# A change to a kernel

A Trainium2 kernel in Tile. Each change is traced through the code before it is run; then its result is given, and at the end why.

## The inputs

From the reference program:

~~~python
D_MODEL = 1024
BATCH = 1
SEQ = 256
DEPTH = 2
N_MIXERS = 2
N_REC_LAYERS = (DEPTH + 1) // 2
N_ATT_LAYERS = DEPTH // 2
EPS = 1e-6
D_RNN = D_MODEL
RG_BLOCKS = 4
RG_BW = D_RNN // RG_BLOCKS
CONV_W = 4
RG_C = 8.0
H_ATT = 16
D_QK = 64
D_V = 64
D_LAT = 128
H_IDX = 8
D_IDX = 64
TOPK_MAX = 256
Q_BLOCK = 128
ATT_SCALE = D_QK ** -0.5
IDX_W_SCALE = (H_IDX ** -0.5) * (D_IDX ** -0.5)
ATT_IN_SPLITS = [H_ATT * D_QK,
                 H_ATT * D_QK + D_LAT,
                 H_ATT * D_QK + D_LAT + H_IDX * D_IDX,
                 H_ATT * D_QK + D_LAT + H_IDX * D_IDX + D_IDX]
ATT_IN_DIM = ATT_IN_SPLITS[-1] + H_IDX
NUM_BUCKETS = 32
MAX_DISTANCE = 128
MAX_EXACT = NUM_BUCKETS // 2
D_FF = 4 * D_MODEL
DEPTH_2 = 1
GRID_W = 64
CTX_LEN = 256
D_BRANCH = D_MODEL // 2
NA_HEAD_DIM = 64
NA_HEADS = D_BRANCH // NA_HEAD_DIM
WIN_ROWS = 8
WIN_COLS = 16
Q_COLS = 16
BAND_COLS = min(Q_COLS + WIN_COLS, GRID_W)
SHORT_CONV_W = 3
CONF_CONV_W = 31
N_BRANCH = 3
NEG_INF = -1e30
def setup_inputs(seed=0):
    out = dict(first_inputs(seed))
    for name, value in second_inputs(seed + 1).items():
        if name != "x":
            out[name + "_2"] = value
    return out
def setup_inputs(seed=0):
    import zlib
    import numpy as np
    out = dict(_drawn_inputs(seed))
    spreads = {}
    factors = {'rec_b_a': 8.0,
     'rec_b_x': 8.0,
     'att_kv_norm_g': 7.488,
     'ctx_2': 2.742,
     'q_norm_g_2': 8.0,
     'k_norm_g_2': 8.0,
     'rpb_2': 52.912,
     'conv_conf_b_2': 8.0,
     'ln_conf_g_2': 5.851,
     'ln_conf_b_2': 25.811}
    for name, (base, spread) in spreads.items():
        noise = np.random.default_rng([zlib.crc32(name.encode()), seed]).standard_normal(out[name].shape)
        drawn = base * np.exp(spread * noise) if base else spread * noise
        out[name] = __import__('jax').numpy.asarray(drawn.astype(out[name].dtype))
    for name, factor in factors.items():
        out[name] = (out[name] * factor).astype(out[name].dtype)
    return out
~~~

## The kernel

This version passes the check below. Parts that the changes do not touch are left out, as marked.

~~~python
import math
from contextlib import ExitStack
import numpy as np
import concourse.bass as bass
import concourse.tile as tile
from concourse import mybir
from concourse._compat import with_exitstack
F32 = mybir.dt.float32
F32R = mybir.dt.float32r
BF = mybir.dt.bfloat16
AF = mybir.ActivationFunctionType
ALU = mybir.AluOpType
# ... lines 13 to 16 left out
P = 128
S = 256
# ... lines 19 to 30 left out
LOWEST = -3e38
# ... lines 32 to 76 left out
def _layout(i):
    i = {k: np.asarray(v) for k, v in i.items()}
# ... lines 79 to 95 left out
    a["vecs"] = np.concatenate([v[n] for n, _ in VEC_SPEC], axis=1)
# ... lines 97 to 112 left out
    a["w_att_ukv"] = st([i["att_w_uk"][0].transpose(2, 0, 1).reshape(P, D),
# ... lines 114 to 134 left out
    a["rpb"] = rp.reshape(8, 960)[:, ::-1]
    return {k: np.ascontiguousarray(x) for k, x in a.items()}
class _Ctx:
    pass
def _tile_stack(ctx, tc, ins, out):
    nc = tc.nc
    K = _Ctx()
# ... lines 142 to 148 stand in the diff
    act = ctx.enter_context(tc.tile_pool(name="act", bufs=1))
    sm = ctx.enter_context(tc.tile_pool(name="sm", bufs=4))
    psum = ctx.enter_context(tc.tile_pool(name="psum", bufs=4, space=PSUM))
    dram = ctx.enter_context(tc.tile_pool(name="dram", bufs=1, space=DRAM))
    def behind(later, earlier):
        tc.add_manual_dep(later.ins, earlier.ins.name,
                          mybir.DependencyInfo(mybir.DependencyClass.Sync, mybir.DependencyReason.DATA),
                          reason="load order")
    def ps(name, tag="ps"):
        return psum.tile([P, 512], F32, name=name, tag=tag)
# ... lines 159 to 170 left out
    def warm(n):
        for _ in range(n):
# ... lines 173 to 187 left out
    def wt_part(raw, hi, lo, src, sl):
        nc.sync.dma_start(raw[:, sl], src[:, sl])
        a = nc.scalar.activation(hi[:, sl], raw[:, sl], AF.Copy)
        wt.last = (nc.gpsimd if K.pool else nc.vector).tensor_sub(lo[:, sl], raw[:, sl], hi[:, sl].bitcast(F32))
        if K.pin:
            pin(a)
            pin(wt.last)
    def wt(src, k):
        raw, hi, lo = wt_tiles()
        wt_part(raw, hi, lo, src, slice(0, CH))
        return [h.rearrange("p (k c) -> p k c", k=k) for h in (hi, lo)]
    def mm3(o, w, x, first, last):
# ... lines 200 to 202 left out
        nc.tensor.matmul(o, wl, xh, start=False, stop=last)
    def prod_a(o, c, xT, nk=KT, k0=0, col=0):
        for k in range(nk):
            mm3(o, [h[:, k0 + k, col * P:(col + 1) * P] for h in c], xT[k], k == 0, k == nk - 1)
    def pair_a(b, src, j0, xT):
        for j in range(2):
            prod_a(b[:, j * S:(j + 1) * S], wt(src[j0 + j], KT), xT)
    def prod_b(o, c, k, half, xk, t, first, last):
        mm3(o, [h[:, t * P:(t + 1) * P] for h in xk], [h[:, k, half * 512:(half + 1) * 512] for h in c],
            first, last)
    def prod_rows(acc, src, k0, xk, first, last, order, late=False):
        c = [wt(src[k0 + k], 1) for k in range(2)]
        if late:
            for xi in range(2):
                for h, t in order:
                    for k in range(2):
                        for n, w in enumerate(c[k][:2 - xi]):
                            nc.tensor.matmul(acc[t][h], xk[k][xi][:, t * P:(t + 1) * P],
                                             w[:, 0, h * 512:(h + 1) * 512],
                                             start=first and xi + k + n == 0, stop=last and xi == 1 and k == 1)
            return
        for h, t in order:
            for k in range(2):
                prod_b(acc[t][h], c[k], 0, h, xk[k], t, first and k == 0, last and k == 1)
# ... lines 227 to 235 left out
    def tail_rows(acc, src, parts):
        c = [(wt(src[k0 + k], 1), xk[k]) for k0, xk in parts for k in range(2)]
# ... lines 238 to 240 left out
        K.tail = tail_chunks(acc, c, 1)
# ... lines 242 to 244 left out
        K.tail = K.tail[n:] if n else []
# ... lines 246 to 248 left out
    def rms_stat(src, scratch_name, power=neg_half, n=D):
        sq = sm.tile([P, D], F32, name="sq", tag="sq", bufs=1)
        s = sm.tile([P, 1], F32, name="ssq")
        nc.scalar.activation(sq[:, :n], src, AF.Square, accum_out=s)
        m = sm.tile([P, 1], F32, name="ms")
        nc.vector.tensor_scalar(m, s, 1.0 / n, EPS, op0=ALU.mult, op1=ALU.add)
        r = sm.tile([P, 1], F32, name="rstd")
        rms_stat.last = nc.gpsimd.tensor_tensor(r, m, power, op=ALU.pow)
        return r
    def transposed(src, gname, order, w_next, mid, end):
# ... lines 259 to 262 left out
        def turn(t, half):
            b = banks[t, half] = ps("xT_ps")
            for i in range(4):
                k = 4 * half + i
                m = turned(b[:, i * P:(i + 1) * P], src[t][:, k * P:(k + 1) * P])
                if i == 0:
                    pin(m)
# ... lines 270 to 326 left out
        for pr in range(KT // 2):
# ... lines 328 to 334 left out
        for pr, b in enumerate(banks):
# ... lines 336 to 355 left out
    def add_to_x(t, h):
        acc, scale = K.sums
# ... lines 358 to 366 left out
    def rec_layer():
        with tc.tile_pool(name="rec", bufs=2) as rp, tc.tile_pool(name="rec1", bufs=1) as r1:
            xT, first = transposed_first(xt, "mix0", ins["w_rec_in"][0], r1)
            def gate_constants():
# ... lines 371 to 388 left out
                s2 = r1.tile([P, 8], F32, name="sp_s2")
# ... lines 390 to 407 left out
            def phase1(n):
# ... lines 409 to 424 left out
                for j in range(2):
                    ct = 2 * n + j
                    nc.scalar.activation(xc[:, j], xr[:, j], AF.Identity, scale=vec("cw", 24 + ct),
                                         bias=vec("cb", ct))
# ... lines 429 to 443 left out
            def phase2(n):
# ... lines 445 to 457 left out
                for j in range(2):
                    ct = 2 * n + j
                    nc.scalar.activation(thr[:, j], pb[0][:, j * S:(j + 1) * S], AF.Tanh, scale=0.5,
                                         bias=hb[:, ct:ct + 1])
                    nc.scalar.activation(thi[:, j], pb[1][:, j * S:(j + 1) * S], AF.Tanh, scale=0.5,
                                         bias=hb[:, 8 + ct:9 + ct])
                    nc.scalar.activation(a[:, j], thr[:, j], AF.Exp, scale=sp4n[:, ct:ct + 1],
                                         bias=sp4n[:, ct:ct + 1])
                    nc.scalar.activation(tt[:, j], thr[:, j], AF.Tanh, scale=sp4[:, ct:ct + 1],
                                         bias=sp4[:, ct:ct + 1])
# ... lines 468 to 472 left out
                st["last"] = nc.vector.scalar_tensor_tensor(v[:, n], asq, 1.0, tt, op0=ALU.add, op1=ALU.mult)
# ... lines 474 to 516 left out
    def mlp(l, mt, hook):
        order = (1, 0) if l else (0, 1)
        w_up = ins[f"w_up{l}"]
        K.pin = True
        ws = [wt(w_up[0], KT)]
# ... lines 522 to 530 left out
        def up_early(xT):
            first.append(ps("up_ps"))
            up_half(xT, [len(first) - 1], range(4))
        xT = transposed(xt, f"mlp{l}", order, lambda: ws.append(wt(w_up[1], KT)), up_early, up_early)
        up_half(xT, range(2), range(4, KT))
        ws += [wt(w_up[2 + i], KT) for i in range(2)]
        K.pin = False
        sc = []
        for t in range(2):
# ... lines 540 to 542 left out
            sc.append(r2)
        acc = accs()
        def up(g):
# ... lines 546 to 551 left out
            if 0 < g < 15:
                b = ps("up_ps")
                for j in range(2):
                    prod_a(b[:, cols[j]], ws[2 + j] if g == 1 else wt(w_up[2 * g + j], KT), xT)
                K.last = nc.scalar.activation(r, b, AF.Relu)
                square(slice(0, 2 * S))
                return hi, lo
            for j in range(2):
                b = first[j] if g == 0 else ps("up_ps")
                if g:
                    prod_a(b[:, :S], wt(w_up[2 * g + j], KT), xT)
                K.last = nc.scalar.activation(r[:, cols[j]], b[:, :S], AF.Relu)
# ... lines 564 to 571 left out
        prev = None
        for g in range(16):
            cur = up(g)
            hook(g)
            if prev is not None and g < 15:
                down(g - 1, prev)
            if g < 15:
                prev = cur
        tail_rows(acc, ins[f"w_down{l}"], [(2 * g, [[m[:, k * S:(k + 1) * S] for m in hT] for k in range(2)])
                                          for g, hT in ((14, prev), (15, cur))])
        K.sums = acc, sc
    def att_layer():
        with tc.tile_pool(name="att", bufs=1) as a1, tc.tile_pool(name="att2", bufs=2) as a2:
            att_body(a1, a2)
    def att_body(a1, a2):
        K.pin = True
        c = [wt(ins["w_att_in"][0], 4)]
        cki = []
        def cki_rows(xT):
            if not cki:
                cki.append(ps("cki_ps"))
            t = len(cki) - 1
            o = cki[0][:, t * S:(t + 1) * S]
            for i in range(2):
                for k in range(KT):
                    xk = xT[k][i][:, t * P:(t + 1) * P]
                    for n, h in enumerate(c[k // 4][:2 - i]):
                        nc.tensor.matmul(o, xk, h[:, k % 4, :], start=i + k + n == 0, stop=i == 1 and k == KT - 1)
            cki.append(t)
        xT = transposed(xt, "mix1", (0, 1), lambda: c.append(wt(ins["w_att_in"][1], 4)), cki_rows, cki_rows)
        wq = [wt(ins["w_att_in"][2 + i], KT) for i in range(2)]
# ... lines 603 to 614 stand in the diff
        nc.vector.tensor_scalar(low[:, P:], noncausal, LOWEST, None, op0=ALU.mult)
        wis = []
        rB = row_bcast(rs, "rB")
        rB2 = rB[:, None, :].to_broadcast([P, 2, S])
        cks = []
        for t in range(2):
            v = a1.tile([P, 200], F32, name=f"cki{t}")
# ... lines 622 to 627 left out
            wis.append(w)
            cn = a2.tile([P, P], F32, name="cn")
            nc.vector.tensor_scalar(cn, v[:, :P], rc, None, op0=ALU.mult)
            cks.append((kk.rearrange("p a b -> p (a b)"), cn))
        K.pin = True
        wq += [wt(ins["w_att_in"][4 + i], KT) for i in range(2)]
        qiT = []
        def qi_pair(j, between=lambda: None):
            b = ps("qi_ps")
# ... lines 637 to 642 left out
            qiT.extend([q[:, 0], q[:, 1]])
        qi_pair(0)
        cT_ps = ps("cT_ps")
        def turn_c():
            for i in range(2):
                for t in range(2):
                    o = (1 - i) * S + t * P
                    m = turned(cT_ps[:, o:o + P], cks[t][i])
                    if i == 0 and t == 0:
                        tc.keep_in_program_order(m)
        kiT = a1.tile([P, S], F32, name="kiT")
        cTh = a1.tile([P, S], F32R, name="cTh")
# ... lines 655 to 663 stand in the diff
            pin(nc.scalar.activation(cTh, cT_ps[:, :S], AF.Copy, scale=vec("kvg")))
            pin(nc.vector.scalar_tensor_tensor(cTl, cT_ps[:, :S], vec("kvg"), cTh.bitcast(F32),
                                               op0=ALU.mult, op1=ALU.subtract))
            next_q()
        uk = wt(ins["w_att_ukv"][0], 1)
        qi_pair(1, turned_c)
        next_q()
        kT = []
        def k_part(j):
            b = ps("k_ps")
            for i in range(2):
                col = (2 * j + i) * P
                mm3(b[:, i * S:(i + 1) * S], [h[:, 0, col:col + P] for h in uk], (cTh, cTl), True, True)
            k = a1.tile([P, 2, S], F32, name=f"kT{j}")
            nc.scalar.activation(k.rearrange("p a b -> p (a b)"), b, AF.Copy)
            kT.extend([k[:, 0], k[:, 1]])
        vt = [a1.tile([P, D], F32, name=f"v{t}") for t in range(2)]
        def v_part(h):
            for t in range(2):
                b = ps("v_ps")
                mm3(b, [m[:, t * P:(t + 1) * P] for m in (cTh, cTl)],
                    [m[:, 0, h * 512:(h + 1) * 512] for m in uv], True, True)
                nc.scalar.activation(vt[t][:, h * 512:(h + 1) * 512], b, AF.Copy)
        for j in range(2):
            k_part(j)
        msk = []
        def scores(t):
            nk = P * (t + 1)
            sc = [a1.tile([P, nk], F32, name=f"score{t}_{i}") for i in range(2)]
            prev = low[:, S - nk:]
            hb = 512 // nk
            parts = []
            for g in range(8 // hb):
                b = ps("sc_ps")
                par, base = g % 2, (g // 2) * 2 * hb
                hl = [base + par + 2 * j for j in range(hb)]
                o = par * 64
                for j, h in enumerate(hl):
                    nc.tensor.matmul(b[:, j * nk:(j + 1) * nk], qiT[h // 2][o:o + 64, t * P:(t + 1) * P],
# ... lines 703 to 714 stand in the diff
                pin(nc.vector.max(out=mx, in_=sc[rd % 2]))
                pin(nc.vector.match_replace(out=sc[(rd + 1) % 2], in_to_replace=mx, in_values=sc[rd % 2],
                                            imm_value=TAKEN))
                yield
            m = a1.tile([P, nk], F32, name=f"msk{t}")
            if t:
                pin(nc.vector.tensor_scalar(m[:, :P], sc[0][:, :P], TAKEN_CUT, NEG, op0=ALU.is_gt, op1=ALU.mult))
            dg = a2.tile([P, P], F32, name="dg")
            pin(nc.vector.scalar_tensor_tensor(dg, sc[0][:, nk - P:], TAKEN_CUT, noncausal,
                                               op0=ALU.is_gt, op1=ALU.max))
            pin(nc.vector.tensor_scalar(m[:, nk - P:], dg, NEG, None, op0=ALU.mult))
            msk.append(m)
        qT = []
        def q_half(i):
            if i == len(qw):
                next_q()
            if i % 2 == 0:
                q_half.b = ps("q_ps", "acc")
            b = q_half.b
            j = i % 2
            prod_a(b[:, j * S:(j + 1) * S], qw[i], xT)
            if j:
                q = a1.tile([P, 2, S], F32, name=f"qT{i // 2}")
                m = nc.vector.scalar_tensor_tensor(q, b.rearrange("p (j s) -> p j s", j=2), 0.125, rB2,
                                                   op0=ALU.mult, op1=ALU.mult)
                if K.pin:
                    pin(m)
                qT.extend([q[:, 0], q[:, 1]])
        oTh = [a1.tile([P, 4, S], F32R, name=f"oT_hi{hf}") for hf in range(2)]
        oTl = [a1.tile([P, 4, S], F32R, name=f"oT_lo{hf}") for hf in range(2)]
        class Group:
            def __init__(self, hf, t):
                self.hf, self.t, self.o, self.left = hf, t, None, None
                self.den = a2.tile([P, 8], F32, name="den")
        def soft(gr, it0):
            hf, t = gr.hf, gr.t
            nk = P * (t + 1)
            hb = 512 // nk
            base = it0 * hb
            got = []
            for par in range(2):
                mb = a2.tile([P, hb, nk], F32, name="l_mb", tag="l_mb", bufs=4)
                a = tz[:, 8 * hf + base + par, :nk]
                nc.vector.tensor_tensor(mb, bass.AP(tensor=a.tensor, offset=a.offset + nk - 1,
                                                    ap=[a.ap[0], [2 * S, hb], [-1, nk]]),
                                        msk[t][:, None, :].to_broadcast([P, hb, nk]), op=ALU.add)
                got.append((ps("l_ps"), mb, [base + par + 2 * j for j in range(hb)]))
            for j in range(hb):
                for par in range(2):
                    o = 64 * par
                    b, _, hl = got[par]
                    hp = 4 * hf + hl[j] // 2
                    nc.tensor.matmul(b[:, j * nk:(j + 1) * nk], qT[hp][o:o + 64, t * P:(t + 1) * P],
                                     kT[hp][o:o + 64, :nk], start=True, stop=True)
            outs = []
            for b, mb, hl in got:
                mx = a2.tile([P, 4], F32, name="l_mx", bufs=4)
                sl = a2.tile([P, hb, nk], F32, name="l_s", tag="l_s", bufs=4)
                for j, h in enumerate(hl):
                    nc.vector.tensor_tensor_reduce(out=sl[:, j], in0=b[:, j * nk:(j + 1) * nk], in1=mb[:, j],
                                                   op0=ALU.add, op1=ALU.max, scale=1.0, scalar=LOWEST,
                                                   accum_out=mx[:, j:j + 1])
                nm = a2.tile([P, 4], F32, name="l_nm", bufs=4)
                nc.vector.tensor_scalar(nm[:, :hb], mx[:, :hb], -1.0, None, op0=ALU.mult)
                for j, h in enumerate(hl):
                    nc.scalar.activation(sl[:, j], sl[:, j], AF.Exp, bias=nm[:, j:j + 1],
                                         accum_out=gr.den[:, h:h + 1])
                outs.append((sl, hl))
            return outs
        def turn(gr, it, sl, hl):
            t = gr.t
            nk = P * (t + 1)
            pp = ps("pT_ps")
            for j in range(len(hl)):
                for kt in range(t + 1):
                    turned(pp[:, j * nk + kt * P:j * nk + (kt + 1) * P],
                           sl[:, j, kt * P:(kt + 1) * P])
            pT = a2.tile([P, len(hl), nk], F32, name="pT", tag="pT", bufs=3)
            with tc.high_priority(offset=QOFF):
                if it % 2:
                    nc.scalar.activation(pT.rearrange("p a b -> p (a b)"), pp, AF.Copy)
                else:
                    nc.vector.tensor_copy(pT.rearrange("p a b -> p (a b)"), pp)
            return pT
        def weigh(gr, it, sl, hl, pT):
            hf, t = gr.hf, gr.t
            if gr.o is None:
                gr.o = ps("o_ps")
            for j, h in enumerate(hl):
                c = hf * 512 + h * 64
                for kt in range(t + 1):
                    m = nc.tensor.matmul(gr.o[:, h * 64:(h + 1) * 64], pT[:, j, kt * P:(kt + 1) * P],
                                         vt[kt][:, c:c + 64], start=kt == 0, stop=kt == t)
                    if j == 0 and kt == 0:
                        tc.keep_in_program_order(m)
            gr.left -= 1
            if gr.left == 0:
                rd = a2.tile([P, 8], F32, name="rden")
                nc.vector.reciprocal(rd, gr.den)
                ob = a2.tile([P, 8, 64], F32, name="o_sb")
                nc.vector.tensor_mul(ob, gr.o.rearrange("p (h d) -> p h d", h=8),
                                     rd[:, :, None].to_broadcast([P, 8, 64]))
                gr.ob = ob
                done.append(gr)
        done = []
        def finish():
            while done:
                gr = done.pop(0)
                hf, t = gr.hf, gr.t
                oT_ps = ps("oT_ps")
                for j in range(4):
                    m = turned(oT_ps[:, j * P:(j + 1) * P],
                               gr.ob[:, 2 * j:2 * j + 2].rearrange("p h d -> p (h d)"))
# ... lines 828 to 833 left out
        def out_step(g, h, t):
            if not accl:
                accl.append(accs())
            if g not in oc:
                oc[g] = [wt(ins["w_att_o"][2 * g + k], 1) for k in range(2)]
            for k in range(2):
                kk = 2 * (g % 2) + k
                prod_b(accl[0][t][h], oc[g][k], 0, h, [m[g // 2][:, kk] for m in (oTh, oTl)], t,
                       g == 0 and k == 0, g == 3 and k == 1)
        def units(*fs):
            return [lambda f=f, a=a: f(*a) for f, *a in fs]
# ... lines 845 to 900 stand in the diff
        out_step(3, 1, 1)
        K.tail = tail_chunks(accl[0], [(oc[g][k], [m[1][:, 2 * (g % 2) + k] for m in (oTh, oTl)])
                                       for g in (2, 3) for k in range(2)], 0)
        K.sums = accl[0], None
    def t5_bias_rows(const):
        rb = const.tile([NBKT, 16], F32, name="rel_bias")
# ... lines 907 to 909 left out
        b = ps("t5_ps")
# ... lines 911 to 917 left out
    def ada_start():
        cond = vec("cond", 0, 16)
        th = sm.tile([P, 16], F32, name="silu_t", bufs=1)
        behind(nc.scalar.activation(th, cond, AF.Tanh, scale=0.5), wt.last)
        nc.vector.scalar_tensor_tensor(th, th, 1.0, cond, op0=ALU.add, op1=ALU.mult)
        nc.vector.tensor_scalar(th, th, 0.5, None, op0=ALU.mult)
        ada.update(sc=th, ad=const.tile([P, 16, 2], F32, name="ada"))
    def ada_steps(pool):
        rows = []
        yield
        for n in range(2):
            c = pool.tile([P, D], F32, name=f"ada_c{n}", bufs=1)
            behind(nc.gpsimd.dma_start(c, ins["crow"][n].to_broadcast([P, D])), K.last)
            th = pool.tile([P, D], F32, name="ada_t", bufs=1)
            behind(nc.scalar.activation(th, c, AF.Tanh, scale=0.5), K.last)
            nc.vector.scalar_tensor_tensor(c, th, 1.0, c, op0=ALU.add, op1=ALU.mult)
            rows.append(c)
        yield
        dot = pool.tile([P, 16, 2], F32, name="ada_dot", bufs=1)
        for j in range(16):
            raw = raw_tile(ins["w_adaT"][j])
            for n in range(2):
                with tc.high_priority(offset=-DOT):
                    nc.vector.tensor_tensor_reduce(out=th, in0=raw, in1=rows[n], op0=ALU.mult, op1=ALU.add,
                                                   scale=1.0, scalar=0.0, accum_out=dot[:, j, n:n + 1])
            if j < 15:
                yield
        nc.vector.scalar_tensor_tensor(ada["ad"], dot, 0.5, vec("bada", 0, 16)[:, :, None].to_broadcast([P, 16, 2]),
                                       op0=ALU.mult, op1=ALU.add)
        yield
    def gate_steps(b1):
# ... lines 949 to 952 left out
        for k in range(KT):
            yield
            nc.vector.scalar_tensor_tensor(acc, raw_tile(ins["w_adag"][k]), ada["sc"][:, 2 * k:2 * k + 1], acc,
                                           op0=ALU.mult, op1=ALU.add)
    def ada_vectors():
        ad = ada["ad"]
        mod = []
        for n in range(2):
            g = const.tile([P, 8], F32, name=f"mod_g{n}")
            nc.vector.scalar_tensor_tensor(g, ad[:, 8:16, n], 1.0, vec("ng", 0, 8), op0=ALU.add, op1=ALU.mult)
            sh = const.tile([P, 8], F32, name=f"mod_s{n}")
            nc.vector.tensor_copy(sh, ad[:, 0:8, n])
            mod.append((g, sh))
        return mod
    def modulated(src, mod, tiles, scratch):
        out_t = []
        for _ in modulated_steps(src, mod, tiles, scratch, out_t):
            pass
        return out_t
    def modulated_steps(src, mod, tiles, scratch, out_t):
        g, sh = mod
        for pr in range(KT // 2):
            b = ps("mT_ps")
            hi, lo = tiles(pr)
            f = scratch.tile([P, 2, S], F32, name="mod_f", tag="s2", bufs=8)
            for j in range(2):
                k = 2 * pr + j
                for t in range(2):
                    turned(b[:, j * S + t * P:j * S + (t + 1) * P], src[t][:, k * P:(k + 1) * P])
            for j in range(2):
                k = 2 * pr + j
                nc.scalar.activation(f[:, j], b[:, j * S:(j + 1) * S], AF.Identity, scale=g[:, k:k + 1],
                                     bias=sh[:, k:k + 1])
# ... lines 986 to 989 left out
    def block2_early(b1, b2, early):
        mod = ada_vectors()
        fgB = b1.tile([P, D], F32, name="fg_row", tag="yT_hi2")
        behind(nc.sync.dma_start(fgB, ins["fgrow"].to_broadcast([P, D])), K.last)
        win = b1.tile([P, 64], F32, name="win")
        behind(nc.sync.dma_start(win, ins["win"]), K.last)
# ... lines 996 to 998 left out
        for rl in range(2):
            behind(nc.sync.dma_start(nb[rl * 64:(rl + 1) * 64, :8 * NBH],
                                     bass.AP(tensor=rp.tensor, offset=rp.offset + 241 + rl * 64,
                                             ap=[[1, 64], [960, 8], [1, NBH]])), K.last)
        nc.vector.memset(nb[:, 8 * NBH:], 0.0)
        for q in range(4):
            sl = nb[:, q * 768:(q + 1) * 768].rearrange("p (a b) -> p a b", b=64)
            nc.vector.tensor_tensor(sl, sl, win[:, None, :].to_broadcast([P, 12, 64]), op=ALU.add)
        def nb_ap(t, h):
            o = h * NBH + 2 * t * 64
            a = nb[:, o:o + S]
            return bass.AP(tensor=a.tensor, offset=a.offset + S - 1,
                           ap=[a.ap[0], [8 * NBH - o, 2], [-1, S]])
        cx = []
        K.cx = []
# ... lines 1014 to 1026 left out
    def block2(b1, b2, early):
        hcT, nb_ap, win, fgB, shared, mod = early
# ... lines 1029 to 1068 left out
        def turn_mod(t):
            g, sh = mod[0]
            xm = K.cx[t][0]
            for half in range(2):
# ... lines 1073 to 1079 left out
                for i in range(4):
                    k = 4 * half + i
                    pin(nc.scalar.activation(f[:, i], b[:, i * P:(i + 1) * P], AF.Identity, scale=g[:, k:k + 1],
                                             bias=sh[:, k:k + 1]))
# ... lines 1084 to 1090 left out
        K.pin = True
# ... lines 1092 to 1098 left out
        K.pin = False
        for r in range(2):
            ctx_rows(r)()
        K.pin = True
# ... lines 1103 to 1112 left out
        K.pin = False
# ... lines 1114 to 1116 left out
            th = b2.tile(list(src.shape), F32, name=name, tag="s1", bufs=6)
# ... lines 1118 to 1120 left out
        def pair(src, i, ws=None):
            b = ps("z_ps", "acc")
            if ws is None:
# ... lines 1124 to 1142 left out
        def head_stat(b):
            sq = b2.tile([P, 8, 64], F32, name="hn_sq", tag="s2", bufs=8)
            nc.scalar.activation(sq.rearrange("p h d -> p (h d)"), b, AF.Square)
            s = b2.tile([P, 8], F32, name="hn_s")
            nc.vector.reduce_sum(s, sq, axis=AX.X)
            nc.vector.tensor_scalar(s, s, 1.0 / 64, EPS, op0=ALU.mult, op1=ALU.add)
            r = b2.tile([P, 8], F32, name="hn_r")
            nc.gpsimd.tensor_tensor(r, s, neg_half.to_broadcast([P, 8]), op=ALU.pow)
            return b, r
        def head_scale(br, dst, t, gcol):
            b, r = br
            n = b2.tile([P, 8, 64], F32, name="hn_n", tag="s2", bufs=8)
            with tc.issue_after(wt.last.ins):
                nc.vector.tensor_mul(n, b.rearrange("p (h d) -> p h d", h=8), r[:, :, None].to_broadcast([P, 8, 64]))
            return n, dst, t, gcol
        kcT = b1.tile([P, 4, S], F32, name="na_kcT")
        cu = []
        for j in range(4):
# ... lines 1161 to 1164 left out
            th = b2.tile([P, S], F32, name="cc_th", tag="s1", bufs=6)
            nc.scalar.activation(th, b[:, S:], AF.Tanh, scale=0.5)
            nc.vector.scalar_tensor_tensor(u[:, 15:15 + S], th, 1.0, b[:, :S], op0=ALU.add, op1=ALU.mult)
            cu.append(u)
            if j == 1:
                with tc.issue_after(wt.last.ins):
                    stats = [head_stat(kctx[t]) for t in range(2)]
            if j == 2:
                ns = [head_scale(stats[t], kcT, t, vec("kg")) for t in range(2)]
        cc = []
        def conv_steps():
            for j in range(4):
                u = cu[j]
                a = b1.tile([P, S], F32, name=f"cc_a{j}")
                yield nc.vector.tensor_scalar(a, u[:, :S], hw[:, j:j + 1], vec("ccb", j), op0=ALU.mult, op1=ALU.add)
                for k in range(1, 31):
                    t = nc.vector.scalar_tensor_tensor(a, u[:, k:k + S], hw[:, 4 * k + j:4 * k + j + 1], a,
                                                       op0=ALU.mult, op1=ALU.add)
                    if k == 30:
                        cc.append(a)
                    yield t
        conv = conv_steps()
        def taps_on(n, after):
            for i in range(n):
                t = next(conv, None)
                if t is not None:
                    behind(t, after)
        def head_T(n, dst, t, gcol):
            tp = ps("hn_ps")
            for j in range(4):
                turned(tp[:, j * P:(j + 1) * P], n[:, 2 * j:2 * j + 2].rearrange("p h d -> p (h d)"))
            nc.scalar.activation(dst[:, :, t * P:(t + 1) * P], tp.rearrange("p (j s) -> p j s", j=4), AF.Copy,
                                 scale=gcol)
        kT = b1.tile([P, 4, S], F32, name="na_kT")
        qT = b1.tile([P, 4, S], F32, name="na_qT")
# ... lines 1200 to 1203 left out
        ns += [head_scale(stats[t], kT, t, vec("kg")) for t in range(2)]
        bk = [banks("acc"), banks("ps")]
        for r in range(4):
            w = wt(ins["w_qkvz"][4 + r], 2)
            proj_rows(bk[1], w, r, hcT)
            proj_rows(bk[0], w, r, hT)
            taps_on(5, wt.last)
            head_T(*ns[r])
        vv = []
        for s in (0, 1):
            for t in range(2):
                v = b1.tile([P, 512], F32, name=f"na_v{s}{t}")
                nc.scalar.activation(v, bk[s][t], AF.Copy)
                vv.append(v)
        bk = [banks("acc")]
        for r in range(4):
            proj_rows(bk[0], wt(ins["w_qkvz"][8 + r], 2), r, hT)
            taps_on(5, wt.last)
        stats = [head_stat(bk[0][t]) for t in range(2)]
        ns = [head_scale(stats[t], qT, t, qgs) for t in range(2)]
        csz = []
        for i in range(2):
            b = pair(ins["w_cc"], 4 + i)
            th = shared(6 + i, F32, f"cc_z{i}")
            thf = th.rearrange("p a b -> p (a b)")
            nc.scalar.activation(thf, b, AF.Tanh, scale=0.5)
            nc.vector.scalar_tensor_tensor(thf, thf, 1.0, b, op0=ALU.add, op1=ALU.mult)
            csz += [th[:, 0], th[:, 1]]
# ... lines 1232 to 1254 stand in the diff
                turned(pp[:, kt * P:(kt + 1) * P], s[:, kt * P:(kt + 1) * P])
            pT = b2.tile([P, 4, P], F32, name="na_p", tag="s2", bufs=8)
            pf = pT.rearrange("p a b -> p (a b)")
            if h % 2:
                nc.scalar.activation(pf, pp, AF.Copy)
            else:
                nc.vector.tensor_copy(pf, pp)
            return pT
        def na_weigh(t, h, pT):
            if h == 0:
                ops.append(ps("na_o"))
            o_ps = ops[t]
            for kt in range(4):
                m = nc.tensor.matmul(o_ps[:, h * 64:(h + 1) * 64], pT[:, kt], vv[kt][:, h * 64:(h + 1) * 64],
                                     start=kt == 0, stop=kt == 3)
                if kt == 0:
                    tc.keep_in_program_order(m)
            if h == 7:
                rd = b2.tile([P, 8], F32, name="na_rd")
                nc.vector.reciprocal(rd, dens[t])
                ob = b1.tile([P, 8, 64], F32, name=f"na_ob{t}")
                nc.vector.tensor_mul(ob, o_ps.rearrange("p (h d) -> p h d", h=8),
                                     rd[:, :, None].to_broadcast([P, 8, 64]))
                obs.append(ob)
        by = {}
        def bb_first(j):
            b = pair(ins["w_bb"], 2 * j)
            cg = b2.tile([P, S], F32, name="bb_cg", tag="s1", bufs=6)
            nc.scalar.activation(cg, b[:, :S], AF.Copy)
            u = b2.tile([P, S + 2], F32, name="bb_u", tag="s1", bufs=6)
# ... lines 1285 to 1287 left out
            y = b2.tile([P, S], F32, name="bb_y", tag="s1", bufs=6)
            nc.vector.tensor_scalar(y, u[:, :S], vec("csw", j), None, op0=ALU.mult)
            for k in range(1, 3):
                nc.vector.scalar_tensor_tensor(y, u[:, k:k + S], vec("csw", 4 * k + j), y, op0=ALU.mult, op1=ALU.add)
# ... lines 1292 to 1300 left out
        def na_z():
            bk = [banks("acc")]
            for r in range(4):
                proj_rows(bk[0], wt(ins["w_qkvz"][12 + r], 2), r, hT)
            for t in range(2):
                th = b2.tile([P, 512], F32, name="na_z", tag="s2", bufs=8)
                nc.scalar.activation(th, bk[0][t], AF.Tanh, scale=0.5)
                nc.vector.scalar_tensor_tensor(th, th, 1.0, bk[0][t], op0=ALU.add, op1=ALU.mult)
                zz.append(th)
        gts = []
        def gate_pair(i):
            if i == 6:
                gate_pair.late = b1.tile([P, 6, 2, S], F32, name="gates_late", tag="nb")
            b = pair(ins["w_gate"], i)
            th = shared(i, F32, f"gate{i}") if i < 6 else gate_pair.late[:, i - 6]
            nc.scalar.activation(th.rearrange("p a b -> p (a b)"), b, AF.Tanh, scale=0.5)
            gts.append(th)
        fill = []
# ... lines 1319 to 1336 stand in the diff
            pass
        for t in range(2):
            obf = obs[t].rearrange("p h d -> p (h d)")
            nc.vector.scalar_tensor_tensor(obf, obf, 0.5, zz[t], op0=ALU.mult, op1=ALU.mult)
            tp = ps("na_oT")
            for j in range(4):
# ... lines 1343 to 1346 left out
        for h in range(2):
            b = ps("gate_ps")
            nc.tensor.matmul(b, half, ada["gate"][:, h * 512:(h + 1) * 512], start=True, stop=True)
            nc.scalar.activation(gate[:, h * 512:(h + 1) * 512], b, AF.Copy)
        b = ps("mu_ps")
        for j in range(4):
            nc.tensor.matmul(b[:, :S], ones, cc[j], start=j == 0, stop=j == 3)
        bv = ps("var_ps")
        for j in range(4):
            nc.vector.tensor_sub(cc[j], cc[j], b[:, :S])
            sq = b2.tile([P, S], F32, name="cc_sq", tag="s1", bufs=6)
# ... lines 1358 to 1363 left out
        nc.vector.tensor_scalar(va, va, EPS, None, op0=ALU.add)
# ... lines 1365 to 1370 left out
        for j in range(4):
            nc.vector.tensor_mul(cc[j], cc[j], rB)
            th = b2.tile([P, S], F32, name="cc_th", tag="s1", bufs=6)
            nc.scalar.activation(th, cc[j], AF.Tanh, scale=hl[:, j:j + 1], bias=hl[:, 4 + j:5 + j])
            nc.vector.tensor_scalar(cc[j], cc[j], vec("lng", j), vec("lnb", j), op0=ALU.mult, op1=ALU.add)
            nc.vector.scalar_tensor_tensor(th, th, 1.0, cc[j], op0=ALU.add, op1=ALU.mult)
# ... lines 1377 to 1381 left out
        for hf in range(2):
            ms = [b1.tile([P, 2, S], F32, name=f"m{jp}", tag=("na_v10", "na_v11", "na_v00", "na_v01")[2 * hf + jp]) for jp in range(2)]
            for br in range(3):
                for jp in range(2):
                    c = wt(ins["w_bout"][2 * (3 * hf + br) + jp], 4)
                    b = ps("mg_ps")
# ... lines 1388 to 1395 left out
                    nc.vector.scalar_tensor_tensor(dst, g, 1.0, bv, op0=ALU.add, op1=ALU.mult)
# ... lines 1397 to 1403 left out
        for h in range(2):
            for t in range(2):
                sl = slice(h * 512, (h + 1) * 512)
                f = b2.tile([P, 512], F32, name="fin", tag="s2", bufs=8)
# ... lines 1408 to 1411 left out
    with tc.tile_pool(name="mlp0", bufs=2) as mp:
        ada_start()
        def hook0(g):
            if g == 0:
                K.steps = ada_steps(mp)
            if g == 2:
                K.t5_rows = t5_bias_rows(mp)
                K.noncausal = const.tile([P, P], F32, name="noncausal")
                behind(nc.gpsimd.dma_start(K.noncausal, ins["noncausal"]), K.last)
# ... lines 1421 to 1425 left out
    with tc.tile_pool(name="blk", bufs=1) as b1, tc.tile_pool(name="blk2", bufs=2) as b2:
        early = []
        def hook1(g):
            if g == 3:
                K.gen = block2_early(b1, b2, early)
# ... lines 1431 to 1435 left out
        mlp(1, lambda name, dt: b2.tile([P, 2 * S], dt, name=name, tag="s2", bufs=8), hook1)
        block2(b1, b2, early[0])
# ... lines 1438 to 1440 left out
def kernel(**inputs):
# ... lines 1442 to 1444 left out
    arrays, ins = {}, {}
    for name, a in _layout(inputs).items():
        arrays[f"in_{name}_dram"] = a
        ins[name] = nc.dram_tensor(f"in_{name}_dram", a.shape, mybir.dt.from_np(a.dtype),
                                   kind="ExternalInput").ap()
# ... lines 1450 to 1454 left out
~~~

## The check

Each version is built for the chip and then run in the instruction-level simulator with its race detector on. The run must end, and the outputs must be finite and agree with the reference within bounds. A version can fail by a data race, a semaphore race, a deadlock, NaN or inf, wrong values, a read of memory that it has not written, or a refusal by the build. The simulator fills memory that was never written with NaN and refuses most reads of bytes that still belong to an earlier tile. Tile gives a tile its slot at its first write; tiles of one tag take their slots in the order in which the code first writes them, while other ready work may be reordered; a deadlock over slots is found when the kernel is built. The race detector takes semaphore waits and drains, with what follows from them, as order. Queue order serves between TensorE's matmuls and transposes, except in the row-tile case below; on another engine it does not order a compute instruction's write after an earlier compute instruction's read, whatever the distance. It also counts as data races, when nothing orders them, two engines on one PSUM bank and 32-partition quadrant, reads included; two matmuls from different row tiles of one tiling mode into one bank and quadrant; and two Pool instructions in which different Q7 cores both read or both write the same 16 partitions, the cores being counted from each operand's start partition. A wait on an engine's compute instruction covers its earlier compute instructions. Most reads of SBUF or PSUM bytes last written under another tensor's name are refused, padding included.

## Change 1, to the kernel above

~~~diff
--- before.py
+++ after.py
@@ -142,7 +142,6 @@
     K.sums = None
     K.pin = True
     K.pool = False
-    K.raised = 0
     pin = tc.keep_in_program_order
     const = ctx.enter_context(tc.tile_pool(name="const", bufs=1))
     wp = ctx.enter_context(tc.tile_pool(name="wp", bufs=3))
@@ -603,12 +602,14 @@
         K.pin = False
         rs = [rms_stat(xt[t], "r") for t in range(2)]
         b = cki[0]
+        tz_after = wt.last
         tz = a1.tile([P, 16, S], F32, name="tz")
-        def load_tz(qs, after):
-            for q in qs:
-                behind(nc.gpsimd.dma_start(tz[:, 4 * q:4 * q + 4],
+        def load_tz(after):
+            for q in range(4):
+                behind(nc.scalar.dma_start(tz[:, 4 * q:4 * q + 4],
                                            bass.AP(tensor=K.t5_rows.tensor, offset=K.t5_rows.offset + 1 + 4 * q * TZW,
                                                    ap=[[1, P], [TZW, 4], [1, S]])), after)
+        load_tz(tz_after)
         noncausal = K.noncausal
         low = a1.tile([P, S], F32, name="low")
         nc.vector.memset(low[:, :P], 0.0)
@@ -655,9 +656,7 @@
         cTl = a1.tile([P, S], F32R, name="cTl")
         qw = []
         def next_q():
-            K.pool = len(qw) in (2, 3)
             qw.append(wt(ins["w_att_in"][6 + len(qw)], KT))
-            K.pool = False
         def turned_c():
             turn_c()
             pin(nc.scalar.activation(kiT, cT_ps[:, S:], AF.Copy))
@@ -703,12 +702,11 @@
                                      kiT[o:o + 64, :nk], start=True, stop=True)
                 r = a2.tile([P, 512], F32, name="sc_r")
                 rl = nc.scalar.activation(r, b, AF.Relu)
-                if t == 0:
-                    load_tz((2 * g, 2 * g + 1), rl)
                 for j, h in enumerate(hl):
-                    pin(nc.vector.scalar_tensor_tensor(sc[0], r[:, j * nk:(j + 1) * nk], wis[t][:, h:h + 1], prev,
+                    m = pin(nc.vector.scalar_tensor_tensor(sc[0], r[:, j * nk:(j + 1) * nk], wis[t][:, h:h + 1], prev,
                                                        op0=ALU.mult, op1=ALU.add))
                     prev = sc[0]
+                    K.scored = m
                 yield
             for rd in range(8):
                 mx = a2.tile([P, 8], F32, name="top8")
@@ -845,56 +843,56 @@
         def run(steps, n=1):
             for _ in range(n):
                 next(steps, None)
-        s0, s1 = scores(0), scores(1)
-        run(s0, 2)
-        next_q()
-        for _ in range(4):
-            run(s1)
-            run(s0)
-        q_half(0)
-        next_q()
-        run(s0)
-        run(s1)
-        K.pool = True
-        uv = wt(ins["w_att_ukv"][1], 1)
-        K.pool = False
-        run(s0)
-        run(s1)
-        q_half(1)
-        for _ in range(2):
-            run(s0)
-            run(s1)
-        run(s0)
-        q_half(2)
-        q_half(3)
-        v_part(0)
-        next_q()
-        run(s1, 5)
-        K.pin = False
-        plan = {1: units((q_half, 4)), 2: units((k_part, 2), (k_part, 3)), 3: units((q_half, 5)),
-                4: units((v_part, 1)), 6: units((q_half, 6)), 7: units((q_half, 7))}
-        for n in range(4):
-            plan[9 + n] = units(*[(out_step, n // 2, n % 2, t) for t in range(2)])
-        plan[13] = units(*[(out_step, 2, h, 1) for h in range(2)])
         items = []
         for hf, t in ((0, 0), (0, 1), (1, 1), (1, 0)):
             gr = Group(hf, t)
             gr.left = 4 if t else 2
-            items += [(gr, it) for it in range(gr.left)]
-        pend = []
-        for n in range(0, 14, 2):
-            cur = []
-            if n < 12:
-                gr, it = items[n]
-                cur = [(gr, it + i, *sh) for i, sh in enumerate(soft(gr, it))]
+            items += [(gr, it) for it in range(0, gr.left, 2)]
+        def soft_pair(m):
+            gr, it = items[m]
+            return [(gr, it + i, *sh) for i, sh in enumerate(soft(gr, it))]
+        def pooled(f):
+            K.pool = True
+            f()
+            behind(wt.last, K.scored)
+            K.pool = False
+        uv = []
+        s0, s1 = scores(0), scores(1)
+        run(s0, 2)
+        next_q()
+        run(s1, 2)
+        q_half(0)
+        run(s1, 2)
+        q_half(1)
+        pooled(lambda: uv.extend(wt(ins["w_att_ukv"][1], 1)))
+        run(s0, 5)
+        pooled(next_q)
+        q_half(2)
+        run(s0, 4)
+        v_part(0)
+        q_half(3)
+        pooled(next_q)
+        pend = soft_pair(0)
+        run(s1, 4)
+        for j in range(2, 4):
+            k_part(j)
+        v_part(1)
+        q_half(4)
+        pooled(next_q)
+        run(s1, 5)
+        K.pin = False
+        fills = [units(), units((q_half, 5)), units(), units((q_half, 6)), units((q_half, 7)), units()]
+        o = [(out_step, g, h, t) for g in range(2) for h in range(2) for t in range(2)]
+        fills += [units(*o[:2]), units(*o[2:4]), units(*o[4:6]), units(*o[6:]),
+                  units(), units((out_step, 2, 0, 1), (out_step, 2, 1, 1))]
+        for m in range(6):
+            cur = soft_pair(m + 1) if m < 5 else []
             for i in range(2):
-                if pend:
-                    pT = turn(*pend[i])
-                for f in plan.get(n + i, ()):
+                pT = turn(*pend[i])
+                for f in fills[2 * m + i]:
                     f()
                 finish()
-                if pend:
-                    weigh(*pend[i], pT)
+                weigh(*pend[i], pT)
             pend = cur
         out_step(3, 0, 1)
         finish()
@@ -1232,23 +1230,28 @@
             head_T(*ns[i])
             taps_on(5, wt.last)
         obs, ops, dens = [], [], []
-        def na_soft(t, h):
-            if h == 0:
+        def na_soft(t, pr):
+            if pr == 0:
                 dens.append(b2.tile([P, 8], F32, name="na_den"))
-            o, pr = 64 * (h % 2), h // 2
-            b = ps("na_l")
-            q = qT[o:o + 64, pr, t * P:(t + 1) * P]
-            nc.tensor.matmul(b[:, :S], q, kT[o:o + 64, pr], start=True, stop=True)
-            nc.tensor.matmul(b[:, S:], q, kcT[o:o + 64, pr], start=True, stop=True)
-            mx = b2.tile([P, 1], F32, name="na_mx")
-            s = b2.tile([P, 512], F32, name="na_s", tag="s2", bufs=8)
-            nc.vector.tensor_tensor_reduce(out=s.rearrange("p (a b) -> p a b", a=2),
-                                           in0=b.rearrange("p (a b) -> p a b", a=2), in1=nb_ap(t, h),
-                                           op0=ALU.add, op1=ALU.max, scale=1.0, scalar=LOWEST, accum_out=mx)
-            nm = b2.tile([P, 1], F32, name="na_nm")
-            nc.vector.tensor_scalar(nm, mx, -1.0, None, op0=ALU.mult)
-            na_soft.last = nc.scalar.activation(s, s, AF.Exp, bias=nm, accum_out=dens[t][:, h:h + 1])
-            return s
+            bs = [ps("na_l") for _ in range(2)]
+            for c, keys in enumerate((kT, kcT)):
+                for par in range(2):
+                    o = 64 * par
+                    nc.tensor.matmul(bs[par][:, c * S:(c + 1) * S], qT[o:o + 64, pr, t * P:(t + 1) * P],
+                                     keys[o:o + 64, pr], start=True, stop=True)
+            got = []
+            for par, b in enumerate(bs):
+                h = 2 * pr + par
+                mx = b2.tile([P, 1], F32, name="na_mx")
+                s = b2.tile([P, 512], F32, name="na_s", tag="s2", bufs=8)
+                nc.vector.tensor_tensor_reduce(out=s.rearrange("p (a b) -> p a b", a=2),
+                                               in0=b.rearrange("p (a b) -> p a b", a=2), in1=nb_ap(t, h),
+                                               op0=ALU.add, op1=ALU.max, scale=1.0, scalar=LOWEST, accum_out=mx)
+                nm = b2.tile([P, 1], F32, name="na_nm")
+                nc.vector.tensor_scalar(nm, mx, -1.0, None, op0=ALU.mult)
+                e = nc.scalar.activation(s, s, AF.Exp, bias=nm, accum_out=dens[t][:, h:h + 1])
+                got.append((t, h, s, e))
+            return got
         def na_turn(s, h):
             pp = ps("na_pT")
             for kt in range(4):
@@ -1319,18 +1322,16 @@
         for j in range(4):
             fill += [lambda j=j: bb_first(j), lambda j=j: bb_second(j)]
         fill += [lambda i=i: gate_pair(i) for i in range(6)] + [na_z]
-        items = [(t, h) for t in range(2) for h in range(8)]
-        pend = None
-        for t, h in items:
-            s = na_soft(t, h)
-            if pend is not None:
-                pT = na_turn(pend[2], pend[1])
+        pend = []
+        for n in range(9):
+            cur = na_soft(n // 4, n % 4) if n < 8 else []
+            for t, h, s, e in pend:
+                pT = na_turn(s, h)
                 if fill:
                     fill.pop(0)()
-                na_weigh(*pend[:2], pT)
-                taps_on(5, na_soft.last)
-            pend = (t, h, s)
-        na_weigh(*pend[:2], na_turn(pend[2], pend[1]))
+                na_weigh(t, h, pT)
+                taps_on(5, e)
+            pend = cur
         for f in fill:
             f()
         for _ in conv:
~~~

### Trace

1. The hunks, in order.
 - `K.raised = 0` goes.
 - `tz` (tile in `a1`): the four loads move from Pool, behind each `rl`, to the ACT queue, all behind `tz_after = wt.last`.
 - `next_q` no longer sets `K.pool`.
 - `scores` drops the tz loads and records `K.scored = m` with `m = pin(...)`.
 - The attention schedule is rewritten: `items` holds pairs, `soft_pair`, `pooled`, `uv` as a list, and `fills` in place of `plan`. Touched are the weight tiles, tags "ps" and "acc", `l_mb`, `l_s`, `den`, `pT`, `qT`, `kT`, `vt`, `msk`, `oTh`, `oTl`.
 - `na_soft` works on two heads with two "ps" banks, and the loop over it changes to 9 trips.

2. `K.raised`: is it read anywhere? No printed line reads it. Lines left out could, so this stays unjudged.

3. `tz`. Each load writes `tz[:, 4 * q:4 * q + 4]`, q = 0..3, so all 16 rows are covered as before, from the same source offsets. The dtype is F32 and there is no cast in sight. The Trainium skill (DMA: Bandwidth & Descriptors) makes a DMA issued from ACT an HWDGE one, and plain copies are legal there. It caps each engine at 65,535 descriptors: 128 partitions by 4 rows is 512 runs over 16 engines, or 32 each. `wt.last` is an earlier instruction, so the edge points backward. The first read is in `soft`, through `a = tz[...]`, a tracked read. This closes.

4. `m = pin(...)`: does `keep_in_program_order` return its argument? The printed lines elsewhere write `m = ...` and then `pin(m)`, never using the result. If it gave None, `behind(wt.last, K.scored)` would fail on `earlier.ins`. The definition is not printed, so the question stays open and no finding rests on it.

5. Generator counts. `scores(0)`: nk = 128, hb = 4, 2 groups, 8 rounds, and the mask on the 11th `next`. The calls are 2 + 5 + 4 = 11. `scores(1)`: nk = 256, hb = 2, 4 groups, 8 rounds, mask on the 13th. The calls are 2 + 2 + 4 + 5 = 13. `soft_pair(0)` has t = 0 and comes after the 11th call of `s0`, so `msk[0]` exists. `soft_pair(1)` comes after `s1` ends. This closes.

6. Weights. `qw` has 2 entries after `turned_c` and the following `next_q`. Then 3 (plain), 4, 5, 6 (pooled). `q_half(2)` uses `qw[2]` with 4 present, `q_half(4)` uses `qw[4]` with 5, `q_half(5)` finds 6, and `q_half(6)` and `q_half(7)` each fetch one. `uk` is last used in `k_part(3)`: after its load come qw0, qw1, qw2, uv, qw3, qw4, six loads. In the earlier order they were qw0 to qw3, uv, qw4, also six. Slot demand is therefore not longer. `uv.extend(...)` receives the hi and lo pair, and `v_part(0)` reads it afterwards. The edges of `pooled` point to an earlier `K.scored`. No cycle.

7. Items. The groups (0,0), (0,1), (1,1), (1,0) give 1, 2, 2, 1 pairs, so six items. Trip m turns and weighs item m while `soft_pair(m + 1)` is issued.
 - `soft_pair(0)`: hp = 0..3, needing `q_half(0..3)` and `k_part(0..1)`; present.
 - `soft_pair(3)` at m = 2: group (1,1), hp = 4, 5; `q_half(5)` sits in `fills[1]`. Present.
 - `soft_pair(4)` at m = 3: hp = 6, 7; `q_half(7)` sits in `fills[4]` (m = 2). Present.
 - `den` has 2 slots: group 3's first write is at m = 2, and group 1 was finished at m = 0. `l_s` has 4 slots, two pending and two current.
 - "ps" banks: `gr.o` 1, `l_ps` 2, `pT_ps` 1, so four at most, and the others drain by themselves.

8. `fills` against `finish`. The trip order is `turn`, then `for f in fills[2 * m + i]`, then `finish()`, then `weigh`. Slot k = 2m + i. List: k0 none, k1 `q_half(5)`, k2 none, k3 `q_half(6)`, k4 `q_half(7)`, k5 none, k6 `o[:2]`, k7 `o[2:4]`, k8 `o[4:6]`, k9 `o[6:]`, k10 none, k11 the g = 2 steps.
 Question: is t = 1 of half 0 turned into `oTh[0]` before k6?
 - Group (0,0): `left` = 2, weighed at k0 and k1, so it enters `done` at the end of k1. `finish()` at k2 handles it.
 - Group (0,1): `left` = 4, weighed at k2, k3, k4, k5. `gr.left == 0` at the end of k5, when `done.append(gr)` runs. The `finish()` of k5 has already run by then.
 - k6 (m = 3, i = 0): `turn`, then `out_step(0, 0, 0)` and `out_step(0, 0, 1)`, and only then `finish()`.
 `o` is built with t innermost, so `o[:2]` is indeed (0,0,0) and (0,0,1).

9. What `out_step(0, 0, 1)` reads. It calls `prod_b(..., [m[g // 2][:, kk] for m in (oTh, oTl)], t, ...)`, which takes `h[:, t * P:(t + 1) * P]`: columns 128..255 of `oTh[0][:, 0]`, `oTh[0][:, 1]` and of `oTl[0]`. The writes of these bytes belong to `finish` for (hf 0, t 1), whose `oT_ps` is filled from `gr.ob`. Lines 828 to 833, the evacuation, are left out, but `gr.ob` of that group holds only row tile t = 1, and nothing earlier has that data. The k2 call has only row tile t = 0 to deliver. Both tiles are allocated once, with `name=f"oT_hi{hf}"` and `name=f"oT_lo{hf}"`, in a pool with bufs=1, so no earlier copy exists under those names.

10. Could Tile reorder the matmul behind the later write? Dependencies follow the order of the code, so the read comes first and the later write is placed after it. The earlier `plan` had the first such step at `plan[9]`, which with its lag of 2 is k7, after the `finish()` of k6. Here it is one slot early. The last pair at k11 is correct: group (1,1) completes at k9 and is finished at k10.

11. Neighbourhood attention. The two parities start at partitions 0 and 64 and write `bs[0]` and `bs[1]`, different banks, so row tiles do not share a bank. `pr` = 0..3 and `h = 2 * pr + par` cover 8 heads for t = 0, 1; trip n = 8 drains. `dens` is appended when pr = 0, twice. `na_weigh` meets h = 0 first and h = 7 last. Banks: two `na_l`, one `na_pT`, one `na_o`. `s2`: four `na_s`, one `na_p` and at most two `na_z`, within 8. Nothing found.

12. Weighing. The early read in steps 8 to 10 occurs on every schedule: `out_step(0, 0, 1)` at k6 takes bytes of `oTh[0]` and `oTl[0]` that no instruction has written under that name. The check refuses such a read before any output is compared. The open point of step 4 would be a build failure, but it rests on an unseen definition. The forecast is a read of unwritten memory, or of bytes still belonging to an earlier tile.

Verdict before the run: it reads memory that it has not written, or goes out of bounds (chance of passing: 4 in 100).

### Result

The version read memory that it had not written, or went out of bounds.

~~~text
RuntimeError: Attempt to read data for sbuf tensor oT_hi0_3406 (id: 559) accessed memory that's potentially conflicting with
  - xc0_249 (line 421, id: 36)
~~~

## Trying a fix

Step 8, with step 9, found this. `oT_hi0_3406` (id 559) is `oTh[0]`, read at k6 before its t = 1 columns are written; `xc0_249` (line 421, id 36) is likely the earlier owner of those bytes. Each half-0 output step must move one slot later.

~~~diff
--- before.py
+++ after.py
@@ -884,6 +884,6 @@
         fills = [units(), units((q_half, 5)), units(), units((q_half, 6)), units((q_half, 7)), units()]
         o = [(out_step, g, h, t) for g in range(2) for h in range(2) for t in range(2)]
-        fills += [units(*o[:2]), units(*o[2:4]), units(*o[4:6]), units(*o[6:]),
-                  units(), units((out_step, 2, 0, 1), (out_step, 2, 1, 1))]
+        fills += [units(), units(*o[:2]), units(*o[2:4]), units(*o[4:6]),
+                  units(*o[6:]), units((out_step, 2, 0, 1), (out_step, 2, 1, 1))]
         for m in range(6):
             cur = soft_pair(m + 1) if m < 5 else []
~~~

The `finish()` of k6 now writes the t = 1 half before `out_step(0, 0, 1)` reads it at k7. The half-0 steps occupy k7 to k10; the g = 2 steps stay at k11, after the `finish()` of k10. Step counts, weight order and accumulator starts stay the same. The run reached the simulator, so `pin` returned something usable in step 4. The remaining risk is a later fault in the unrun attention tail or the regrouped neighbourhood attention. Chance of passing: 85 in 100.

The patched version passed the check.

The run confirms the shift and shows no further fault; the patched version was not run on a chip. The patch cures the fault. It gives up the filler at k6, where `fills` is now empty, and uses k10 instead. "Each half-0 output step must move" is false: only `out_step(0, 0, 1)` at k6 read early. `out_step(0, 0, 0)` reads the t = 0 columns, which the `finish()` of k2 delivers, and the steps at k7 and later already stood after the `finish()` of k6. Calling `finish()` before the fills in each slot is another place to mend (not run).

## Why change 1 failed

The deciding rule is the check's own, that most reads of bytes last written under another tensor's name are refused, a matmul's read of `oTh[0]` here among them. Before the change, the first output step stood at `plan[9]`, which is k7, after the `finish()` of k6. A chip would be harmed too (not run): in code order the matmul reads before the write, so it would multiply stale bytes. The write itself, the evacuation in `finish()`, is left out, but the passing run places it there: between the fills of k6 and those of k7 only `finish()`, `weigh` and `turn` run, and the printed `weigh` and `turn` do not write `oTh`.

The trace in hindsight. The forecast was right. Step 8 decided it; steps 9 and 10 tied it to the tiles read. Recounted: 11 and 13 generator calls, six weight loads after `uk`, six items, twelve fills, `plan[9]` at k7.

The result settles steps 2 and 4: the build reached simulation, so neither the removed `K.raised` nor `m = pin(...)` stopped it. Step 9 rested on the left-out evacuation in `finish`. Step 7's "the others drain by themselves" was a guess; the build found no slot deadlock, in the failing version or in the patched version. The trace claimed no second fault, and the passing run shows none.

To carry over. When fill work in a software-pipelined loop is re-slotted, number the slots and check that the `finish()` that delivers a group's output comes, in code order, before the first fill that reads it, counting the order of fill and `finish()` inside one slot.
